# A change to a kernel

A Trainium2 kernel in raw Bass. Each change is traced through the code before it is run; then its result is given, and at the end why.

## The inputs

From the reference program:

~~~python
D_MODEL = 1024
BATCH = 1
SEQ = 256
DEPTH = 1
CHUNK = 64
EPS = 1e-6
RWKV_HEAD = 64
RWKV_HEADS = 8
RWKV_WIDTH = RWKV_HEADS * RWKV_HEAD
DECAY_LORA = 64
ICLR_LORA = 64
GATE_LORA = 128
GN_EPS = 64e-5
MLSTM_HEADS = 4
MLSTM_DK = 64
MLSTM_DV = 128
MLSTM_QK = MLSTM_HEADS * MLSTM_DK
MLSTM_WIDTH = MLSTM_HEADS * MLSTM_DV
CONV_WIDTH = 4
GATE_SOFTCAP = 15.0
MIX_WIDTH = RWKV_WIDTH + MLSTM_WIDTH
RWKV_COLS = 3 * RWKV_WIDTH + DECAY_LORA + ICLR_LORA + GATE_LORA
MLSTM_COLS = 2 * MLSTM_QK + 2 * MLSTM_WIDTH + 2 * MLSTM_HEADS
IN_COLS = RWKV_COLS + MLSTM_COLS
N_GROUPS = 4
EXPERTS_PER_GROUP = 8
N_EXPERTS = N_GROUPS * EXPERTS_PER_GROUP
TOP_K = 2
D_EXPERT = 256
DEPTH_2 = 2
N_EVEN = (DEPTH_2 + 1) // 2
N_ODD = DEPTH_2 // 2
GLA_HEADS = 4
GLA_DK = 64
GLA_DV = 128
GLA_RANK = 16
GLA_TAU = 16.0
GLA_CHUNK = 64
GLA_QK = GLA_HEADS * GLA_DK
GLA_V = GLA_HEADS * GLA_DV
SWA_HEADS = 8
SWA_KV_HEADS = 2
SWA_HEAD_DIM = 64
SWA_GROUP = SWA_HEADS // SWA_KV_HEADS
WINDOW = 128
def setup_inputs(seed=0):
    out = dict(first_inputs(seed))
    for name, value in second_inputs(seed + 1).items():
        if name != "x":
            out[name + "_2"] = value
    return out
def setup_inputs(seed=0):
    import zlib
    import numpy as np
    out = dict(_drawn_inputs(seed))
    spreads = {}
    factors = {'ada_b': 4.535,
     'mix_norm_w': 8.0,
     'rwkv_w_up': 25.304,
     'rwkv_k_k': 200.0,
     'rwkv_k_a': 4.478,
     'rwkv_gn_w': 64.0,
     'rwkv_gn_b': 200.0,
     'mlstm_conv_b': 200.0,
     'mlstm_i_b': 64.0,
     'mlstm_hn_w': 64.0,
     'ffn_norm_w': 34.528,
     'moe_b_group': 64.0,
     'moe_b_router': 64.0,
     'final_norm_w': 2.718,
     'gla_b_gate_2': 8.0,
     'gla_norm_w_2': 23.933,
     'attn_sinks_2': 200.0,
     'rwkv_w0': 8.0,
     'mlstm_conv_w': 8.0,
     'mlstm_f_b': 8.0,
     'ada_b_2': 2.956,
     'rel_bias_2': 20.594,
     'pool_scale_2': 5.947}
    for name, (base, spread) in spreads.items():
        noise = np.random.default_rng([zlib.crc32(name.encode()), seed]).standard_normal(out[name].shape)
        drawn = base * np.exp(spread * noise) if base else spread * noise
        out[name] = __import__('jax').numpy.asarray(drawn.astype(out[name].dtype))
    for name, factor in factors.items():
        out[name] = (out[name] * factor).astype(out[name].dtype)
    return out
~~~

## The kernel

This version passes the check below. Parts that the changes do not touch are left out, as marked.

~~~python
from contextlib import ExitStack
import concourse.bass as bass
from concourse import mybir
F32 = mybir.dt.float32
BF16 = mybir.dt.bfloat16
F32R = mybir.dt.float32r
I32 = mybir.dt.int32
ALU = mybir.AluOpType
ACT = mybir.ActivationFunctionType
AX_X = mybir.AxisListType.X
P = 128
D = 1024
# ... lines 13 to 15 left out
CH = 64
# ... lines 17 to 25 left out
RING = 8
CAP = 15.0
NG, EG = 4, 8
QE = 4
QUADS = NE // QE
CAPQ = P // QE
# ... lines 32 to 53 left out
STEP = {
# ... lines 55 to 65 left out
    "pn.row": 1,
    "pp.band": 24,
    "w.shift": 24,
# ... lines 69 to 76 stand in the diff
    "r.sqrt": 11,
    "r.sig": 10,
    "r.u": 2,
    "r.kt": 7,
# ... lines 81 to 94 left out
    "l1.sd1": 8,
    "l1.sd0": 4,
    "l0.sd1": 8,
# ... lines 98 to 111 stand in the diff
    "n.v": 11, "w.prmc": 1, "w.gb": 2, "w.pre": 2, "m.conv": 16, "m.rows": 23, "m.z": 32, "m.pt": 38, "m.ss":
    48, "m.s": 50,  "r.sq": 2,    "r.pend": 13, "r.bh": 14,
    "r.bend": 15, "r.q": 18, "r.bon": 19, "i.done": 56, "y.sub0": 3, "y.var0": 6, "y.done0": 10, "y.sub1": 13,
# ... lines 115 to 122 stand in the diff
    "l1.ss1": 3, "l1.xn1": 4, "l1.mod": 4, "l1.vh": 6, "l1.v": 8, "l1.x0": 12, "z.ss0": 2,
    "l1.x1": 16, "z.ss1": 4, "z.out1": 5, "n.t": 4, "w.prm": 1, "w.if": 2, "m.bc": 1, "m.sc0": 2, "m.sc1": 3,
    "m.num": 4,       "o.t": 8, "q.t": 4,
    "e.lgt": 1, "e.rt": 2, "e.rank": 3, "bn.t": 4, "bg.lr": 1, "bg.z": 2, "bg.at0": 3, "bg.tr": 5, "bg.ds": 6, "bg.o": 7, "bs.s0": 1,
    "bs.tr0": 7, "bs.o0": 13, "bs.o": 14, "l0.t": 4,  "pp.mm": 4, "l1.t": 4,
}
class Counter:
    def __init__(self, eng, sem, n=0):
        self.eng, self.sem, self.n = eng, sem, n
    def link(self, ins):
        self.n += 1
        ins.then_inc(self.sem, 1)
        self.eng.wait_ge(self.sem, self.n)
    def mark(self, ins):
        self.n += 1
        ins.then_inc(self.sem, 1)
    def at(self, name):
        assert STEP[name] == self.n, (name, self.n)
def program(nc, A, out):
    ctx = ExitStack()
    with ctx:
# ... lines 144 to 147 left out
        ps = ctx.enter_context(nc.psum_tensor("ps", [P, 8, 512], F32))
        x_sb = sb("x_sb", [P, TT, D])
        def sb_twice(name, shape):
            whole = sb(name, shape)
# ... lines 152 to 163 left out
        def area(kb, words):
            return arena[:, int(kb * KB):int(kb * KB) + words]
        def area_r(kb, words):
            return arena_r[:, int(kb * KB):int(kb * KB) + words]
        u = area(0, 14 * 256).rearrange("p (i t) -> p i t", t=SEQ)
# ... lines 169 to 176 stand in the diff
        convraw = area(42, 4 * 259).rearrange("p (i t) -> p i t", i=4)
        rbuf = area(50, 1024).rearrange("p (a n) -> p a n", a=TT)
        ubuf = area(54, 1024).rearrange("p (a n) -> p a n", a=TT)
        xn = area(50, 2048).rearrange("p (a n) -> p a n", a=TT)
        state = area(58, 2048).rearrange("p (c i v) -> p c i v", c=4, i=4)
# ... lines 182 to 187 left out
        grk = hT[:, :, :].rearrange("p k t -> p (k t)").rearrange("p (g h s) -> p g h s", g=4, h=4)
        dtmp = sb("dtmp", [P, 512])
        ident = sb("ident", [P, P])
        ones = sb("ones", [P, P])
        headsel = sb("headsel", [P, 2])
        masks = sb("masks", [P, 8, P])
# ... lines 194 to 198 left out
        m_ak, m_rb, m_causal = masks[:, 5, :], masks[:, 2, :], masks[:, 6, :]
# ... lines 200 to 223 left out
        v = {s: sem("v_" + s) for s in "c n w m r i s p y o q e f bn bp bg bs bo l0 pn pp l1 z".split()}
        a = {s: sem("a_" + s) for s in "c n w m r i s o q e f bn bp bg bs bo l0 pn l1 z".split()}
        g = {s: sem("g_" + s) for s in "c n m r y q f bn bp bg pp".split()}
        t = {s: sem("t_" + s) for s in "n w m r i o q e bn bg bs bo l0 pn pp l1".split()}
# ... lines 228 to 234 left out
        t_ada, t_as, t_u, t_ds, t_y, t_out = (sem(n) for n in ("t_ada", "t_as", "t_u", "t_ds", "t_y", "t_out"))
        tmp_slot = (6, 7, 0, 5, 1, 4, 3)
# ... lines 237 to 243 stand in the diff
        mcol = area(28, 128).rearrange("p (a n) -> p a n", a=TT)
        mem = area(28.5, 8).rearrange("p (a n) -> p a n", a=TT)
# ... lines 246 to 269 left out
        both = dtmp[:, :].rearrange("p (i s) -> p i s", i=4)
# ... lines 271 to 312 left out
        swm = area(18, 64)
        f2 = lambda kb: area(kb, 512).rearrange("p (i t) -> p i t", i=2)
# ... lines 315 to 321 stand in the diff
        ggn = area(38, GLA_DV)
        gsq = area(78, 1024).rearrange("p (a n) -> p a n", a=TT)
# ... lines 324 to 374 left out
        iF, iA, iB, iC, iD, iQ = (scratch(i) for i in range(6))
# ... lines 376 to 379 left out
        def chunk2(x):
            return x.rearrange("p i (c s) -> p i c s", s=CH)
        def bank_of(step, gi):
            return (4 * step + gi) % 8
        def bank4(step, gi):
            return ps[:, bank_of(step, gi), :].rearrange("p (h s) -> p h s", h=4)
        def blocks(step, gi):
# ... lines 387 to 396 stand in the diff
            ("M", iC, iQ, 1, 3, ("a", 1)),
            ("M", iD, iC, 2, None, ("a", 2)),
            ("M", iC, iD, None, None, ("v", 7)),
            ("M", iA, iQ, 3, 7, ("a", 3)),
            ("M", iB, iA, 4, None, ("a", 4)),
            ("M", iC, iQ, 5, 8, ("v", 8)),
            ("T", iQ, None, None, 9, ("a", 5)),
# ... lines 404 to 452 left out
        def g_rstd(pool, c, st, tt):
            pool.wait_ge(v[st], STEP[f"{st}.ss{tt}"])
# ... lines 455 to 473 left out
        def a_norm(act, st, shift, scale, after=None, between=None, meanwhile=None, out=hT, hi=None, bank=0):
# ... lines 475 to 483 left out
        def a_norm_out(act, c, st, shift, scale, meanwhile=None, out=hT, hi=None, bank=0):
            if meanwhile:
                meanwhile(c)
            act.wait_ge(v[st], STEP[st + ".mod"])
# ... lines 488 to 496 left out
        def v_mean(dve, c, st, tt):
            dve.wait_ge(a[st], STEP[f"{st}.sq{tt}"])
# ... lines 499 to 521 left out
        def v_residual_norm(dve, c, st, gate, base, ready, nst, shift, scale, mod=None, out=hT, together=False, bank=0):
# ... lines 523 to 535 left out
        def v_norm(dve, st, shift, scale, mod=None, meanwhile=None):
# ... lines 537 to 544 left out
        def v_norm_out(dve, c, st, shift, scale, mod=None, out=hT, bank=0):
# ... lines 546 to 561 left out
        def t_norm(pe, st, after=None, between=None, bank=0):
# ... lines 563 to 565 left out
            for tt in range(TT):
# ... lines 567 to 569 left out
                for k in range(KT):
                    o = (k % 2) * 256 + tt * P
                    src = xn[:, tt, k::8] if st == "n" else xn[:, tt, P * k:P * k + P]
# ... lines 573 to 583 left out
        def down_in(sp, i, f):
            q = ITEMS[i][1]
            home = down_w[:, :, f, :] if i not in DOWN_HOME else gu_w[:, DOWN_HOME[i], :, D * f:D * f + D]
            src = A["moe_w_down"][0][QE * q:QE * q + QE].rearrange("e (p h) n -> p e h n", h=2)
            sp.dma_start(home, src[:, :, f, :]).then_inc(moe_in[4 + f], 16)
# ... lines 589 to 593 left out
        def main_half_in(sp, i, half, blocks=range(QE)):
# ... lines 595 to 605 left out
        def over_half_in(pool, i, half):
# ... lines 607 to 609 left out
            rows = A[("moe_w_gate", "moe_w_up")[half]][0].rearrange("e (p t) n -> (e p) (t n)", p=P)
# ... lines 611 to 615 left out
        def over_down_in(pool, i):
# ... lines 617 to 621 left out
            rows = A["moe_w_down"][0].rearrange("e (p h) n -> (e p) (h n)", h=2)
# ... lines 623 to 667 left out
        def sp_tail(sp):
            gv_chunk(sp, 12)
            sp.wait_ge(bias_out, 16)
            sp.dma_start(scratch_d.rearrange("h (q l) -> h q l", q=P)[:, 1:P, :],
                         scratch_d[:, 0:384].unsqueeze(1).to_broadcast([SWA_H, P - 1, 384])).then_inc(bias_out, 16)
# ... lines 673 to 689 left out
            sp.wait_ge(g["y"], STEP["y.free"])
# ... lines 691 to 694 left out
            sp.wait_ge(g["y"], STEP["y.const"])
# ... lines 696 to 730 left out
        def sp_block2(sp):
            for i, (kind, c0) in enumerate(stream2):
                if i >= RING:
                    first = 0 if i == RING else 4 * (i - RING) + 4
# ... lines 735 to 755 left out
            sp.wait_ge(g["bp"], STEP["bp.zero"])
# ... lines 757 to 804 left out
        def _(sp):
# ... lines 806 to 808 left out
            for i, (kind, n) in enumerate(stream):
# ... lines 810 to 816 left out
                if kind == "ada":
                    vec, q = n // 4, n % 4
                    src = A["ada_w"][0].rearrange("(p t) n -> p t n", t=8)[:, 2 * q:2 * q + 2, vec * D:(vec + 1) * D]
                    sp.dma_start(dst.rearrange("p (t n) -> p t n", t=2), src).then_inc(ring_in[i % RING], 16)
                else:
                    src = A["w_in"][0].rearrange("(p t) n -> p t n", t=8)[:, :, 256 * n:256 * n + 256]
                    sp.dma_start(dst.rearrange("p (t n) -> p t n", t=8), src).then_inc(ring_in[i % RING], 16)
# ... lines 824 to 844 left out
        def _(pool):
# ... lines 846 to 929 left out
            for rows in (slice(0, 64), slice(64, 128)):
                k(nc.gpsimd.tensor_copy(ident64[rows, :], ident[rows, rows]))
            c.at("c.masks")
            c = Counter(pool, g["m"])
            pool.wait_ge(v["m"], STEP["m.ss"])
            c.link(nc.gpsimd.tensor_tensor(small[:, 8:16], small[:, 8:16], nhalf[:, 0:8], ALU.pow))
            c.at("m.rs")
# ... lines 937 to 944 stand in the diff
            pool.wait_ge(ada_done, 48)
            pool.wait_ge(v["r"], STEP["r.kmod"])
            c.link(nc.gpsimd.tensor_tensor(rkp[:, :, :], u[:, 0:4, :], kmod[:, :, :], ALU.mult))
            c.link(nc.gpsimd.tensor_tensor(rkp[:, :, :], rkp[:, :, :], rk_c.unsqueeze(2).to_broadcast([P, 4, SEQ]), ALU.mult))
            c.at("r.rkp")
            pool.wait_ge(a["r"], STEP["r.exp"])
            c.link(nc.gpsimd.tensor_tensor(kh[:, :, :], kmod[:, :, :], pinv[:, :, :], ALU.mult))
# ... lines 952 to 1001 left out
            g_rstd(pool, cn, "bn", 1)
            for tt in range(TT):
                pool.wait_ge(v["f"], STEP[f"f.ss{tt}"])
                cf.link(nc.gpsimd.tensor_tensor(f_var[tt], f_var[tt], nhalf[:, 0:1], ALU.pow))
                cf.at(f"f.rstd{tt}")
            c = Counter(pool, g["bp"])
# ... lines 1008 to 1014 stand in the diff
            c.link(nc.gpsimd.iota(pcnti, pattern=[[1, 16]], base=1, channel_multiplier=0))
            c.link(nc.gpsimd.tensor_copy(pcnt, pcnti))
            for gi in range(4):
                c.link(nc.gpsimd.tensor_scalar(short[:, gi, :], pcnt, float(2 ** (gi + 1)), 0.5 ** (gi + 1), ALU.min, ALU.mult))
            c.at("bp.len")
            c = Counter(pool, g["bg"])
            pool.wait_ge(v["bg"], STEP["bg.ss"])
# ... lines 1022 to 1037 left out
            pool.wait_ge(v["bo"], STEP["bo.len"])
# ... lines 1039 to 1041 left out
            pool.wait_ge(v["bo"], STEP["bo.x1"])
# ... lines 1043 to 1046 left out
        def a_mlp_loop(act, layer):
# ... lines 1048 to 1055 left out
            def chunk(m, j, first=False, last=False):
# ... lines 1057 to 1061 left out
                for r in range(2):
                    s_ = 4 * (j % 2) + 2 + r
                    act.wait_ge(mlp_in[s_], ring2_n[s_] + 64 * layer + 16 * (m + j // 2) + 16)
                    nc.scalar.copy(mlp_hi[s_], ring[:, s_, :]).then_inc(a_w2, 1)
# ... lines 1066 to 1077 left out
        def a_w1_hi(act, layer, m, j, parts=(0, 1)):
            for r in parts:
                s_ = 4 * (j % 2) + r
                act.wait_ge(mlp_in[s_], ring2_n[s_] + 64 * layer + 16 * (m + j // 2) + 16)
                nc.scalar.copy(mlp_hi[s_], ring[:, s_, :]).then_inc(a_w1, 1)
        def a_hT_hi(act, st, hi, half):
            act.wait_ge(v[st], STEP[st + (".vh", ".v")[half]])
            k = 4 * half
            nc.scalar.copy(hi[:, k:k + 4, :], hT[:, k:k + 4, :]).then_inc(a_hi, 1)
# ... lines 1087 to 1095 left out
        def a_squares_t(act, layer, m, j, tt):
            act.wait_ge(t_ft, 16 * layer + 4 * m + 2 * j + tt + 1)
            nc.scalar.copy(fact_hi[:, tt], ps[:, 6 + tt, :].rearrange("p (f n) -> p f n", f=4)).then_inc(a_ft, 1)
# ... lines 1099 to 1128 left out
        def v_chunk(dve, layer, m, j, first=False, last=False, pieces=()):
# ... lines 1130 to 1159 left out
        def t_mlp_loop(pe, layer):
            def up(m, j, tt, first=False):
# ... lines 1162 to 1164 left out
                for k in range(KT):
# ... lines 1166 to 1169 left out
                    tok, cols = slice(P * tt, P * tt + P), slice(512 * (k % 4), 512 * (k % 4) + 512)
# ... lines 1171 to 1223 left out
        def mod3_rows(pe):
            pe.wait_ge(v_ada2, ADA1 + 32)
            for vec in range(2):
                for h in range(2):
                    rows = slice(64 * vec + 32 * h, 64 * vec + 32 * h + 32)
# ... lines 1229 to 1231 left out
        def t_zero(pe):
            for j in range(4):
                for q in range(4):
                    ins = nc.tensor.matmul(ps[:, j, P * q:P * q + P], zeros_b, zeros_b, start=True, stop=True,
                                           skip_group_check=True)
            return ins
        @block.scalar
        def _(act):
# ... lines 1240 to 1252 left out
            act.wait_ge(g["c"], STEP["c.zeros"])
# ... lines 1254 to 1284 left out
            nc.scalar.copy(ebc, ps[0:SWA_H, 4, 0:384]).then_inc(a_bias, 1)
# ... lines 1286 to 1300 left out
            def a_row(j):
                act.wait_ge(t_gv, 4 * j + 4)
                nc.scalar.copy(gv_row[j], ps[:, gv_bank[j], :]).then_inc(a_gv, 1)
# ... lines 1304 to 1318 left out
            act.wait_ge(v["r"], STEP["r.scan"])
            c.link(nc.scalar.activation(pcum[:, :, :], cum[:, :, :], ACT.Exp, scale=-DECAY))
            c.link(nc.scalar.activation(pinv[:, :, :], cum[:, :, :], ACT.Exp, scale=DECAY))
            c.at("r.exp")
            act.wait_ge(t["r"], STEP["r.gu"])
            c.link(nc.scalar.copy(gtok[:, :, :], ps[:, 0:2, :]))
            c.at("r.gtok")
            act.wait_ge(t["r"], STEP["r.vt"])
            c.link(nc.scalar.copy(vtok[:, :, :], ps[:, 2:4, :]))
# ... lines 1328 to 1340 stand in the diff
            c.link(nc.scalar.copy(kend_t[:, :, :], ps[:, 4:6, :]))
            c.at("r.tok")
            a_row(2)
            c = Counter(act, a["i"])
            for step, src, dst in INV_A:
                for gi in range(4):
                    act.wait_ge(t["i"], 4 * src + gi + 1)
# ... lines 1348 to 1363 left out
            for tt in range(TT):
                if tt:
                    group_root(1)
                tok = slice(P * tt, P * tt + P)
# ... lines 1368 to 1375 left out
            act.wait_ge(g["y"], STEP["y.const"])
# ... lines 1377 to 1420 left out
            act.wait_ge(v["bn"], STEP["bn.v"])
            act.wait_ge(g["bp"], STEP["bp.zero"])
# ... lines 1423 to 1451 left out
            c.at("bg.ln")
            copied(1)
            act.wait_ge(v["bg"], STEP["bg.scan"])
            c.link(nc.scalar.activation(eb[:, :, :], nb2[:, :, :], ACT.Exp, scale=-1.0 / 16))
# ... lines 1456 to 1465 stand in the diff
            c.at("bg.ket")
            c = Counter(act, a["bs"])
            def out_hi_copy(q):
                act.wait_ge(ring2[(9 + q) % RING], 32)
                c.link(nc.scalar.copy(out_hi[q], ring[:, (9 + q) % RING, :]))
                c.at(f"bs.hi{q}")
            for i in range(4, 9):
# ... lines 1473 to 1475 left out
                if i == 6:
                    act.wait_ge(t["bg"], STEP["bg.o"])
                    out_hi_copy(0)
                    act.wait_ge(v["bg"], STEP["bg.ss"])
# ... lines 1480 to 1485 left out
            def exp_part(part):
                act.wait_ge(v["bs"], STEP[f"bs.sub{part}"])
# ... lines 1488 to 1493 left out
            def weights_t(j):
                act.wait_ge(t["bs"], STEP["bs.tr0"] + j)
                c.link(nc.scalar.copy(p_t[:, 4 * j:4 * j + 4, :], ps[:, bs_bank[j], :].rearrange("p (j q) -> p j q", j=4)))
            ch = Counter(act, a["bo"])
            def out_t(k):
                act.wait_ge(t["bo"], k // 2 + 1)
# ... lines 1500 to 1563 left out
        def _(dve):
# ... lines 1565 to 1649 left out
            dve.wait_ge(a["m"], STEP["m.exp"])
            dve.wait_ge(g["c"], STEP["c.masks"])
# ... lines 1652 to 1663 left out
            den, rec = small[:, 16:24], small[:, 24:32]
# ... lines 1665 to 1681 left out
            dve.wait_ge(g["m"], STEP["m.rs"])
# ... lines 1683 to 1691 left out
            nc.vector.tensor_copy(c2_b, ccol[:, 8:16].unsqueeze(2).to_broadcast([P, 8, 32])).then_inc(v_fin, 1)
# ... lines 1693 to 1724 left out
            dve.wait_ge(a["r"], STEP["r.exp"])
# ... lines 1726 to 1749 left out
            dve.wait_ge(a["r"], STEP["r.tok"])
            for step, (kind, src, arg, dst) in enumerate(INV_V):
                for gi in range(4):
                    if src is not None:
                        dve.wait_ge(t["i"], 4 * src + gi + 1)
                    if kind == "whole":
                        ins = nc.vector.tensor_tensor(dst[:, gi], bank4(src, gi), m4(arg), ALU.mult)
                    elif kind == "mask":
                        ins = nc.vector.tensor_tensor(dst[:, gi], blocks(src, gi), m4(arg[:, 0:64]), ALU.mult)
                    elif kind == "maskF":
                        if step == V_A16:
                            dve.wait_ge(a["i"], gi + 1)
                        ins = nc.vector.tensor_tensor(dst[:, gi], iF[:, gi], m4(arg[:, 0:64]), ALU.mult)
# ... lines 1763 to 1770 stand in the diff
            c.at("i.done")
            c = Counter(dve, v["s"])
            dve.wait_ge(g["r"], STEP["r.zero"])
# ... lines 1774 to 1846 left out
            dve.wait_ge(g["y"], STEP["y.const"])
# ... lines 1848 to 1896 left out
            dve.wait_ge(g["y"], STEP["y.const"])
# ... lines 1898 to 1912 left out
            first = small[:, 4:6]
            second = small[:, 6:8]
# ... lines 1915 to 1997 left out
            def final_var(tt):
                dve.wait_ge(a["f"], STEP[f"f.sq{tt}"])
# ... lines 2000 to 2002 left out
            def both_var(tt):
                dve.wait_ge(a["bn"], STEP[f"bn.sq{tt}"])
# ... lines 2005 to 2007 left out
            def both_out(tt):
                dve.wait_ge(g["bn"], STEP[f"bn.rstd{tt}"])
# ... lines 2010 to 2034 left out
            dve.wait_ge(a["bg"], STEP["bg.ln"])
# ... lines 2036 to 2040 left out
            dve.wait_ge(a["bg"], STEP["bg.exp"])
            dve.wait_ge(a["bp"], 2)
# ... lines 2043 to 2045 left out
            c.link(nc.vector.tensor_copy(gdec[:, :, :], chunk2(eb)[:, :, :, CH - 1]))
            c.link(nc.vector.tensor_tensor(chunk2(kend2), chunk2(kg), gdec[:, :, :].unsqueeze(3).to_broadcast([P, 2, NC, CH]),
                                           ALU.mult))
            c.at("bg.kend")
            for n in range(8, 14):
                mod1_step(dve, n)
# ... lines 2052 to 2061 stand in the diff
            dve.wait_ge(t["bg"], STEP["bg.ds"])
            dve.wait_ge(g["bp"], STEP["bp.zero"])
            for ch in range(NC - 1):
                for hh in range(2):
                    q, e = slice(64 * hh, 64 * hh + 64), slice(P * hh, P * hh + P)
# ... lines 2067 to 2071 left out
            for i in (4, 5):
                dve.wait_ge(a["bp"], i + 1)
# ... lines 2074 to 2084 left out
            dve.wait_ge(g["bg"], STEP["bg.rs"])
# ... lines 2086 to 2099 left out
            for q in range(3):
                dve.wait_ge(a["bs"], STEP[f"bs.hi{q}"])
# ... lines 2102 to 2115 left out
            for j in range(6):
                dve.wait_ge(t["bs"], STEP["bs.s0"] + j)
# ... lines 2118 to 2127 left out
            def out_lo(cb, k):
                dve.wait_ge(a["bo"], k // 2 + 1)
# ... lines 2130 to 2134 left out
            dve.wait_ge(a["bs"], STEP["bs.es"])
# ... lines 2136 to 2140 left out
            dve.wait_ge(a["bs"], STEP["bs.hi3"])
            c.link(trailing(nc.vector, ring_lo[:, 12 % RING, :], ring[:, 12 % RING, :], out_hi[3]))
            for tt in range(TT):
                dve.wait_ge(t["bs"], STEP["bs.o0"] + tt)
# ... lines 2145 to 2152 left out
            dve.wait_ge(g["bp"], STEP["bp.len"])
            c.link(nc.vector.reciprocal(short[:, :, :], short[:, :, :]))
            c.at("bo.len")
            v_residual_norm(dve, c, "bo", gate2[0][:, :], 4, lambda j: dve.wait_ge(t_bout, j + 1), "l0", *mod_of[1],
                            mod=lambda _: v_w1_lo(dve, 0, 0, 0, (0,)), together=True)
# ... lines 2158 to 2191 left out
            v_residual_norm(dve, cp, "pp", gate2[2][:, :], 0, lambda j: dve.wait_ge(t["pp"], j + 1), "l1", *mod_of[3],
                            mod=last_mod, together=True, bank=4)
# ... lines 2194 to 2216 left out
        def _(pe):
            pe.wait_ge(g["c"], STEP["c.ident"])
            def mod_rows(vec):
                for q in range(4):
                    loaded(pe, ("ada", 4 * vec + q))
                    w = slot(("ada", 4 * vec + q)).rearrange("p (t m k) -> p t k m", t=2, k=KT)
                    for r in range(2):
                        for h in range(2):
                            quad = slice(64 * r + 32 * h, 64 * r + 32 * h + 32)
                            ins = nc.tensor.matmul(ps[quad, 4 + vec, :].rearrange("p (k m) -> p k m", k=4), c1_b[:, 2 * q + r, :],
                                                   w[:, r, 4 * h:4 * h + 4, :], start=q == 0, stop=q == 3,
                                                   skip_group_check=True)
# ... lines 2229 to 2238 left out
            pe.wait_ge(g["c"], STEP["c.zeros"])
# ... lines 2240 to 2243 left out
            def hT_wait(k):
                if k in (0, 1, 4, 5):
                    pe.wait_ge(v["n"], STEP["n.mod"] + 1 + (0, 1, 4, 5).index(k))
# ... lines 2247 to 2287 left out
            pe.wait_ge(v["m"], STEP["m.rows"])
# ... lines 2289 to 2319 left out
            pe.wait_ge(v["m"], STEP["m.ss"])
# ... lines 2321 to 2326 left out
            def gv(n):
                vec, q = n // 4, n % 4
                pe.wait_ge(gv_in[n % 4], gv_base[n % 4] + 16 * (n // 4 + 1))
                for r in range(2):
                    for h in range(2):
                        quad = slice(64 * r + 32 * h, 64 * r + 32 * h + 32)
                        ins = nc.tensor.matmul(ps[quad, gv_bank[vec], :], c2_b[:, 2 * q + r, :],
                                               gv_home[n][:, D * r + 512 * h:D * r + 512 * h + 512], start=q == 0, stop=q == 3,
                                               skip_group_check=True)
# ... lines 2336 to 2351 left out
            for i in range(4):
                for j in range(2):
                    o, rows = (i % 2) * 256, slice(64 * j, 64 * j + 64)
# ... lines 2355 to 2358 left out
            pe.wait_ge(v["r"], STEP["r.sq"])
# ... lines 2360 to 2379 left out
            pe.wait_ge(g["r"], STEP["r.rkp"])
            pe.wait_ge(a["r"], STEP["r.vtok"])
# ... lines 2382 to 2394 left out
            pe.wait_ge(v["r"], STEP["r.bend"])
            to_tokens(bend, 6, "r.bt")
            gv(10)
            pe.wait_ge(g["r"], STEP["r.kend"])
# ... lines 2399 to 2423 stand in the diff
                    return nc.tensor.matmul(o, lhs[rows, gi, hh], vtok[rows, tt, 64 * h:64 * h + 64], start=True, stop=True)
                return nc.tensor.matmul(o, lhs[rows, gi, hh], rhs[rows, gi, hh], start=True, stop=True)
            for step, (kind, lhs, rhs, need_a, need_v, free) in enumerate(INV_T):
                if step == 1:
                    pe.wait_ge(a["r"], STEP["r.tok"])
                    pe.wait_ge(g["c"], STEP["c.masks"])
                for g0 in (0, 2):
                    if need_a is not None:
                        pe.wait_ge(a["i"], 4 * need_a + g0 + 2)
                    if need_v is not None:
                        pe.wait_ge(v["i"], 4 * need_v + g0 + 2)
# ... lines 2435 to 2442 stand in the diff
                        block(step, kind, lhs, rhs, g0 + 1, 1, hh)
                    for hh in range(4):
                        first = block(step, kind, lhs, rhs, g0, 1, hh)
                        second = block(step, kind, lhs, rhs, g0 + 1, 0, hh)
                        if hh == 3:
                            c.mark(first)
                            c.mark(second)
            def mixer_out(tt, parts):
                for i in parts:
                    cols = slice(P * i, P * i + P)
                    for hf in range(2):
                        ch = 2 * tt + hf
                        nc.tensor.matmul(ps[CH * hf:CH * hf + CH, 4 + tt, cols], ar[:, i, 1, CH * ch:CH * ch + CH],
# ... lines 2456 to 2464 stand in the diff
            between = {(0, 2): lambda: gv(12), (1, 0): lambda: gv(13), (1, 1): lambda: gv(14), (1, 2): lambda: gv(15),
                       (2, 0): lambda: mixer_out(0, (0,)), (2, 1): lambda: mixer_out(0, (1,)),
                       (2, 2): lambda: mixer_out(0, (2,)), (3, 0): lambda: mixer_out(0, (3,))}
            def meanwhile(ch, step):
                if (ch, step) in between:
                    between[ch, step]()
            pe.wait_ge(v["i"], STEP["i.done"])
            pe.wait_ge(g["r"], STEP["r.zero"])
            for ch in range(NC):
                r0, tt = CH * (ch % 2), ch // 2
                rows, toks = slice(r0, r0 + CH), slice(CH * ch, CH * ch + CH)
                if ch:
                    pe.wait_ge(v["s"], 5 * ch)
                    for i in range(4):
                        ins = nc.tensor.matmul(ps[rows, 0, P * i:P * i + P], ar[:, i, 0, toks], state[:, ch, i, :],
                                               start=True, stop=True)
                    ins.then_inc(t_as, 1)
# ... lines 2482 to 2488 stand in the diff
                if ch < NC - 1:
                    pe.wait_ge(a["s"], ch + 1)
                    for i in range(4):
                        cols = slice(P * i, P * i + P)
                        nc.tensor.matmul(ps[:, 2, cols], bend_t[rows, tt, cols], ubuf[rows, tt, cols], start=True, stop=False)
                        ins = nc.tensor.matmul(ps[:, 2, cols], kend_t[rows, tt, cols], vtok[rows, tt, cols],
# ... lines 2495 to 2535 left out
            for k in range(KT):
                rows = slice(64 * (k % 2), 64 * (k % 2) + 36)
                ins = nc.tensor.matmul(ps[rows, 7, 0:256], w_rt[:, k, :], hT[:, k, :], start=k < 2, stop=k >= KT - 2,
                                       skip_group_check=True)
# ... lines 2540 to 2543 left out
            pe.wait_ge(g["y"], STEP["y.const"])
# ... lines 2545 to 2551 left out
            pe.wait_ge(g["c"], STEP["c.masks"])
# ... lines 2553 to 2580 left out
            def gate_up(i, half):
# ... lines 2582 to 2588 left out
                for k in range(KT):
# ... lines 2590 to 2593 left out
                    for j in range(QE):
                        rows = slice(CAPQ * j, CAPQ * j + CAPQ)
# ... lines 2596 to 2608 left out
            def down(i):
# ... lines 2610 to 2616 left out
                for f in range(2):
                    down_landed(pe, i, f)
                    for h in range(2):
                        for j in range(QE):
                            rows = slice(CAPQ * j, CAPQ * j + CAPQ)
                            ins = nc.tensor.matmul(ps[rows, 6 + h, :], tb[:, P * f + CAPQ * j:P * f + CAPQ * j + CAPQ],
                                                   down_row(i, j)[:, D * f + 512 * h:D * f + 512 * h + 512], start=f == 0, stop=f == 1,
                                                   skip_group_check=True)
                    ins.then_inc(t_dn, 1)
            def scatter(i):
# ... lines 2627 to 2630 left out
                for part, y in enumerate((y_hi, y_lo)):
                    if part:
                        pe.wait_ge(v_ye, 2 * i + 2)
                    for tt in range(TT):
                        for h in range(2):
                            ins = nc.tensor.matmul(ps[:, 2 * tt + h, :], owns[:, P * tt:P * tt + P], y[:, 512 * h:512 * h + 512],
                                                   start=i == 0 and part == 0, stop=i == NI - 1 and part == 1,
                                                   skip_group_check=True)
# ... lines 2639 to 2680 left out
            pe.wait_ge(v["bn"], STEP["bn.v"])
            pe.wait_ge(a["bn"], STEP["bn.a"])
            pe.wait_ge(par2_in, 16 * 7)
            def projection(i):
                pe.wait_ge(ring2[i % RING], 16 * (i // RING + 1))
                if i >= 2:
                    pe.wait_ge(a["bp"], i - 1)
                if i in (6, 7):
                    pe.wait_ge(v["bp"], i - 5)
# ... lines 2690 to 2710 left out
            pe.wait_ge(a["bg"], STEP["bg.glr"])
            for i in range(2):
                ins = nc.tensor.matmul(ps[:, 1, 256 * i:256 * i + 256], w_gg[:, P * i:P * i + P], glr_t, start=True, stop=True)
            c.mark(ins)
            c.at("bg.z")
            projection(1)
            projection(2)
            pe.wait_ge(v_ada2, 8)
# ... lines 2719 to 2729 stand in the diff
            pe.wait_ge(v["bg"], STEP["bg.kend"])
            for tt in range(TT):
                for i in range(2):
                    ins = nc.tensor.transpose(ps[:, 0, 256 * tt + P * i:256 * tt + P * i + P], kend2[:, i, P * tt:P * tt + P], ident[:, :])
            c.mark(ins)
            c.at("bg.tr")
            projection(4)
            pe.wait_ge(a["bg"], STEP["bg.ket"])
            pe.wait_ge(v["bg"], STEP["bg.at"])
            pe.wait_ge(v_fin, 1 + FIN[1, 2])
            for ch in range(NC - 1):
                rows, tt = slice(CH * (ch % 2), CH * (ch % 2) + CH), ch // 2
# ... lines 2742 to 2748 left out
            pe.wait_ge(v["bg"], STEP["bg.state"])
# ... lines 2750 to 2765 left out
            pe.wait_ge(a["bp"], STEP["bp.a"])
# ... lines 2767 to 2786 left out
            def out_products(k0):
                for j in range(4):
                    for k in range(k0, k0 + 4):
                        if j == 0 and k % 2 == 0:
                            pe.wait_ge(v["bo"], k // 2 + 1)
                        cols = slice(D * (k % 2) + 512 * (j % 2), D * (k % 2) + 512 * (j % 2) + 512)
                        tok = slice(P * (j // 2), P * (j // 2) + P)
# ... lines 2794 to 2799 left out
            for j in range(6):
                if j % 2 == 0:
                    pe.wait_ge(a["bs"], STEP[f"bs.exp{j // 2}"])
# ... lines 2803 to 2809 left out
            pe.wait_ge(a["bs"], STEP["bs.pt0"])
# ... lines 2811 to 2815 left out
            pe.wait_ge(a["bs"], STEP["bs.pt"])
# ... lines 2817 to 2823 left out
            pe.wait_ge(v["bg"], STEP["bg.lo"])
            out_products(0)
            pe.wait_ge(v["bs"], STEP["bs.y"])
# ... lines 2827 to 2834 left out
            for k in range(KT):
# ... lines 2836 to 2838 left out
                if k % 4 == 3:
                    c.mark(ins)
# ... lines 2841 to 2847 stand in the diff
                ins = nc.tensor.matmul(ps[:, 6 + k // 4, o:o + P], xn[:, 1, P * k:P * k + P], band1[:, k // 2, :],
                                       start=False, stop=True, skip_group_check=True)
                if k % 4 == 3:
                    c.mark(ins)
# ... lines 2852 to 2890 left out
def kernel(**inputs):
# ... lines 2892 to 2897 left out
    for name in _INS + ["hots"]:
        a = distance_buckets() if name == "hots" else _np.ascontiguousarray(inputs[name])
        arrays[f"in_{name}_dram"] = a
        A[name] = nc.dram_tensor(f"in_{name}_dram", a.shape, _mybir.dt.from_np(a.dtype), kind="ExternalInput").ap()
# ... lines 2902 to 2905 left out
~~~

## The check

Each version is built for the chip and then run in the instruction-level simulator with its race detector on. The run must end, and the outputs must be finite and agree with the reference within bounds. A version can fail by a data race, a semaphore race, a deadlock, NaN or inf, wrong values, a read of memory that it has not written, or a refusal by the build. The simulator fills memory that was never written with NaN and refuses most reads of bytes that still belong to an earlier tile.

## Change 1, to the kernel above

~~~diff
--- before.py
+++ after.py
@@ -69,8 +69,7 @@
     "w.mod": 27,
     "r.kmod": 8,
     "r.scan": 6,
-    "r.tok": 21,
-    "r.pad": 19,
+    "r.tok": 17,
     "r.vtok": 15,
     "r.gtok": 14,
     "r.exp": 13,
@@ -98,14 +97,14 @@
     "l0.sd0": 4,
     "q.sd1": 8,
     "q.sd0": 4,
-    "c.ident": 7, "c.zeros": 22, "n.rstd0": 1, "n.rstd1": 2, "c.masks": 49, "m.rs": 1, "r.zero": 9, "r.rkp": 5, "r.kh": 6, "r.kend": 7,   "y.free": 2, "y.const": 12,   "f.rstd0": 1,
-    "bn.rstd0": 1, "f.rstd1": 2, "bn.rstd1": 2, "bp.zero": 4, "bp.len": 10, "bg.rs": 1,
+    "c.ident": 7, "c.zeros": 22, "n.rstd0": 1, "n.rstd1": 2, "c.masks": 49, "m.rs": 1, "r.zero": 7, "r.rkp": 3, "r.kh": 4, "r.kend": 5,   "y.free": 2, "y.const": 12,   "f.rstd0": 1,
+    "bn.rstd0": 1, "f.rstd1": 2, "bn.rstd1": 2, "bp.zero": 3, "bp.len": 9, "bg.rs": 1,
       "c.sig": 1, "n.sq0": 1, "n.sq1": 2, "n.row0": 3, "n.row1": 4, "n.a": 8, "w.col7": 1, "w.col8": 2,
     "m.lf": 4, "w.col9": 3, "m.sig": 5, "w.col10": 4, "w.col11": 5, "m.exp": 7, "w.col12": 6, "w.col0": 7,
     "w.col1": 8, "w.col2": 9, "w.col3": 10, "w.col4": 11, "w.col5": 12, "w.col6": 13,
          "i.a": 40, "o.hT0": 4, "o.hT1": 8,
       "q.a": 12, "e.lgt": 1, "e.expg": 2, "e.expd": 3, "f.sq0": 1, "bn.sq0": 1, "f.sq1": 2, "bn.sq1":
-    2, "bn.a": 6, "bg.glr": 1, "bg.zb": 3, "bg.ln": 6, "bg.exp": 8, "bg.pad": 10, "bg.ket": 11, "bp.a": 13,
+    2, "bn.a": 6, "bg.glr": 1, "bg.zb": 3, "bg.ln": 6, "bg.exp": 8, "bg.ket": 9, "bp.a": 13,
     "bs.hi0": 1, "bs.hi1": 2, "bs.hi2": 3, "bs.exp0": 11, "bs.exp1": 15, "bs.pt0": 17, "bs.exp2": 21, "bs.es": 22, "bs.pt": 26, "bs.hi3": 27, "bo.hT": 4,
       "l0.a": 12,
     "l1.a": 12,   "n.ss0": 1, "n.ss1": 2, "n.xn0": 3, "n.xn1": 4, "n.mod": 7, "n.vh": 9,
@@ -115,8 +114,8 @@
     "y.var1": 16, "y.done1": 20, "o.gate": 1, "o.x0": 5, "q.ss0": 1, "q.xn0": 2, "o.x1": 9, "q.ss1": 3,
     "q.xn1": 4, "q.mod": 4, "q.vh": 6, "q.v": 8, "e.lgt": 1, "e.g": 4, "e.d": 22, "e.cw": 31, "e.mk": 32, "e.pick": 52, "e.rk": 56, "f.mod": 2, "f.x0": 6,
     "f.w0": 7, "f.ss0": 8, "f.x1": 13, "f.w1": 14, "f.ss1": 15, "f.n1": 18, "bn.ss0": 1, "bn.xn0": 2, "f.own1": 23, "bn.ss1": 3,
-    "bn.xn1": 4, "bn.mod": 4, "bn.vh": 6, "bn.v": 8, "bg.scan": 4, "bg.kt": 6, "bg.kend": 8, "bg.at": 10,
-    "bg.state": 22, "bg.ss": 26, "bg.y": 31, "bg.lo": 34, "bs.sub0": 6, "bs.sub1": 11, "bs.sub2": 16, "bs.den": 20, "bs.y": 23, "bo.lo":
+    "bn.xn1": 4, "bn.mod": 4, "bn.vh": 6, "bn.v": 8, "bg.scan": 4, "bg.kt": 6, "bg.kend": 8, "bg.at": 12,
+    "bg.state": 24, "bg.ss": 28, "bg.y": 33, "bg.lo": 36, "bs.sub0": 6, "bs.sub1": 11, "bs.sub2": 16, "bs.den": 20, "bs.y": 23, "bo.lo":
     4, "bo.len": 5, "bo.x0": 9, "l0.ss0": 1, "l0.xn0": 2, "bo.x1": 13, "l0.ss1": 3, "l0.xn1": 4, "l0.mod": 4,
     "l0.vh": 6, "l0.v": 8, "l0.x0": 12, "pn.ss0": 1, "pn.xn0": 2, "l0.x1": 16, "pn.ss1": 3, "pn.xn1": 4,
         "pp.x0": 5, "l1.ss0": 1, "l1.xn0": 2, "pp.x1": 9,
@@ -169,8 +168,6 @@
         grb = area(0, 16 * 128).rearrange("p (g h s) -> p g h s", g=4, h=4)
         lakv = area(8, 1024).rearrange("p (a n) -> p a n", a=TT)
         ar = area(14, 2048).rearrange("p (i k t) -> p i k t", i=4, k=2)
-        bhz = area(22, 2048).rearrange("p (h t) -> p h t", h=8)
-        khz = area(30, 2048).rearrange("p (h t) -> p h t", h=8)
         vtok = area(38, 1024).rearrange("p (a n) -> p a n", a=TT)
         bend_t = area(42, 1024).rearrange("p (a n) -> p a n", a=TT)
         kend_t = area(46, 1024).rearrange("p (a n) -> p a n", a=TT)
@@ -237,7 +234,7 @@
         def tmp(i):
             s_ = tmp_slot[i // 2]
             return ring[:, s_, 1024 * (i % 2):1024 * (i % 2) + 1024].rearrange("p (i t) -> p i t", i=4)
-        lw, cum, av, pcum, pinv, kn, kx, sq, kmod, bh, kh, bend, kend, rkp = (tmp(i) for i in range(14))
+        lw, cum, av, pcum, pinv, kn, kx, sq, kmod, bh, bend, kh, kend, rkp = (tmp(i) for i in range(14))
         ysq = ring[:, 6, 0:1024].rearrange("p (a n) -> p a n", a=TT)
         yterm = ring[:, 7, 0:1024].rearrange("p (a n) -> p a n", a=TT)
         mz = area(22, 4 * 384).rearrange("p (h n) -> p h n", h=4)
@@ -315,7 +312,6 @@
         zb, az, nb2, eb, enb, kend2 = (f2(kb) for kb in (40, 42, 44, 46, 48, 50))
         ket = area(52, 512).rearrange("p (a n) -> p a n", a=TT)
         at = area(54, 1024).rearrange("p (a h t) -> p a h t", a=TT, h=4)
-        ktz = area(58, 1024).rearrange("p (h t) -> p h t", h=4)
         sg_state = area(64, 2048).rearrange("p (c i v) -> p c i v", c=4, i=2)
         qg, kg = f2(72), f2(74)
         gdec = area(76, 8).rearrange("p (i c) -> p i c", i=2)
@@ -387,10 +383,10 @@
             return ps[:, bank_of(step, gi), 0:256].rearrange("p (h s) -> p h s", h=4)
         INV_T = [
             ("F", None, None, None, None, None),
-            ("G", bhz, 0, None, None, None),
-            ("G", khz, 0, None, None, ("a", 0)),
-            ("G", bhz, 1, None, None, ("v", 0)),
-            ("G", khz, 1, None, None, ("v", 1)),
+            ("G", bh, 0, None, None, None),
+            ("G", kh, 0, None, None, ("a", 0)),
+            ("G", bh, 1, None, None, ("v", 0)),
+            ("G", kh, 1, None, None, ("v", 1)),
             ("V", iD, None, None, 1, ("v", 4)),
             ("M", iB, iA, None, 2, ("v", 5)),
             ("M", iA, iB, None, 2, ("v", 6)),
@@ -937,8 +933,6 @@
             c = Counter(pool, g["r"])
             pool.wait_ge(bias_out, 16)
             pool.wait_ge(v["m"], STEP["m.s"])
-            c.link(nc.gpsimd.memset(bhz[:, :, :], 0.0))
-            c.link(nc.gpsimd.memset(khz[:, :, :], 0.0))
             pool.wait_ge(v["w"], STEP["w.shift"])
             pool.wait_ge(t["n"], STEP["n.t"])
             c.link(nc.gpsimd.memset(state[:, :, :, :], 0.0))
@@ -1008,7 +1002,6 @@
             pool.wait_ge(v["bn"], STEP["bn.v"])
             pool.wait_ge(t["bn"], STEP["bn.t"])
             c.link(nc.gpsimd.memset(gate2[3][:, :], 0.0))
-            c.link(nc.gpsimd.memset(ktz[:, :, :], 0.0))
             c.link(nc.gpsimd.memset(kz[:, :, :, :], 0.0))
             c.link(nc.gpsimd.memset(sg_state[:, :, :, :], 0.0))
             c.at("bp.zero")
@@ -1328,13 +1321,6 @@
             c.at("r.vtok")
             a_row(0)
             a_row(1)
-            act.wait_ge(g["r"], STEP["r.kh"])
-            c.link(nc.scalar.copy(khz[0:64, 0::2, :], kh[0:64, :, :]))
-            c.link(nc.scalar.copy(khz[64:128, 1::2, :], kh[64:128, :, :]))
-            act.wait_ge(v["r"], STEP["r.bh"])
-            c.link(nc.scalar.copy(bhz[0:64, 0::2, :], bh[0:64, :, :]))
-            c.link(nc.scalar.copy(bhz[64:128, 1::2, :], bh[64:128, :, :]))
-            c.at("r.pad")
             act.wait_ge(t["r"], STEP["r.bt"])
             c.link(nc.scalar.copy(bend_t[:, :, :], ps[:, 6:8, :]))
             act.wait_ge(t["r"], STEP["r.kt"])
@@ -1456,10 +1442,6 @@
             c.link(nc.scalar.activation(enb[:, :, :], nb2[:, :, :], ACT.Exp, scale=1.0 / 16))
             c.at("bg.exp")
             copied(2)
-            act.wait_ge(v["bg"], STEP["bg.kt"])
-            c.link(nc.scalar.copy(ktz[0:64, 0::2, :], kg[0:64, :, :]))
-            c.link(nc.scalar.copy(ktz[64:128, 1::2, :], kg[64:128, :, :]))
-            c.at("bg.pad")
             copied(3)
             act.wait_ge(t["bg"], STEP["bg.tr"])
             c.link(nc.scalar.copy(ket[:, :, :], ps[:, 0, :].rearrange("p (a n) -> p a n", a=2)))
@@ -1763,8 +1745,8 @@
                     elif kind == "ident":
                         ins = nc.vector.tensor_tensor(dst[:, gi], iB[:, gi], m4(ident64), ALU.add)
                     elif kind == "lakv":
-                        ins = nc.vector.tensor_copy(lakv[:, gi // 2, 256 * (gi % 2):256 * (gi % 2) + 256],
-                                                    ps[:, bank_of(src, gi), 0:256])
+                        ins = nc.vector.tensor_copy(lakv[:, gi // 2, :].rearrange("p (h e n) -> p e h n", h=4, e=2)[:, gi % 2],
+                                                    blocks(src, gi))
                     else:
                         ins = nc.vector.tensor_tensor(dst[:, gi], dst[:, gi], blocks(src, gi), ALU.add)
                     c.link(ins)
@@ -2052,10 +2034,11 @@
             for part in (1, 2):
                 finished(1, part, 3 + part)
             dve.wait_ge(g["bp"], STEP["bp.len"])
+            dve.wait_ge(t["bg"], STEP["bg.at0"] + 1)
             for tt in range(TT):
-                dve.wait_ge(t["bg"], STEP["bg.at0"] + tt)
-                c.link(nc.vector.tensor_tensor(at[:, tt], ps[:, 2 + tt, :].rearrange("p (h t) -> p h t", h=4),
-                                               m_rb.unsqueeze(1).to_broadcast([P, 4, P]), ALU.mult))
+                for e in range(2):
+                    c.link(nc.vector.tensor_tensor(at[:, tt, e::2], ps[:, 2 + e, 256 * tt:256 * tt + 256].rearrange("p (h t) -> p h t", h=2),
+                                                   m_rb.unsqueeze(1).to_broadcast([P, 2, P]), ALU.mult))
             c.at("bg.at")
             for n in range(14, 19):
                 mod1_step(dve, n)
@@ -2399,25 +2382,23 @@
             to_tokens(kend, 4, "r.kt")
             gv(11)
             c = Counter(pe, t["i"])
-            pe.wait_ge(a["r"], STEP["r.pad"])
+            pe.wait_ge(v["r"], STEP["r.q"])
             pe.wait_ge(v["w"], STEP["w.mod"])
             pe.wait_ge(a_gv, 3)
             pe.wait_ge(v_fin, 1 + FIN[0, 0])
-            def whole(step, gi, lhs, rhs):
+            def whole(step, gi, lhs, rhs, hh):
                 tok = slice(P * (gi // 2), P * (gi // 2) + P)
-                for hh in range(4):
-                    h = 4 * (gi % 2) + hh
-                    ins = nc.tensor.matmul(bank4(step, gi)[:, hh], lhs[:, h, tok], ar[:, h // 2, rhs, tok], start=True, stop=True)
-                c.mark(ins)
+                q = slice(64 * (gi % 2), 64 * (gi % 2) + 64)
+                return nc.tensor.matmul(bank4(step, gi)[:, hh], lhs[q, hh, tok], ar[q, hh, rhs, tok], start=True, stop=True)
             def block(step, kind, lhs, rhs, gi, ch, hh):
-                tt, h = gi // 2, 4 * (gi % 2) + hh
-                rows = slice(CH * ch, CH * ch + CH)
+                tt, h = gi // 2, 2 * hh + gi % 2
+                rows, q = slice(CH * ch, CH * ch + CH), slice(64 * (gi % 2), 64 * (gi % 2) + 64)
                 tok = slice(P * tt + CH * ch, P * tt + CH * ch + CH)
                 o = ps[rows, bank_of(step, gi), CH * hh:CH * hh + CH]
                 if kind == "F":
-                    return nc.tensor.matmul(o, ar[:, h // 2, 0, tok], bhz[:, h, tok], start=True, stop=True)
+                    return nc.tensor.matmul(o, ar[q, hh, 0, tok], bh[q, hh, tok], start=True, stop=True)
                 if kind == "G":
-                    return nc.tensor.matmul(o, lhs[:, h, tok], ar[:, h // 2, rhs, tok], start=True, stop=True)
+                    return nc.tensor.matmul(o, lhs[q, hh, tok], ar[q, hh, rhs, tok], start=True, stop=True)
                 if kind == "T":
                     return nc.tensor.matmul(o, lhs[rows, gi, hh], ident64[rows, :], start=True, stop=True)
                 if kind == "V":
@@ -2435,8 +2416,11 @@
                     if free is not None:
                         pe.wait_ge({"a": a, "v": v}[free[0]]["i"], 4 * free[1] + g0 + 2)
                     if kind == "G" and rhs == 1:
-                        whole(step, g0, lhs, rhs)
-                        whole(step, g0 + 1, lhs, rhs)
+                        for hh in range(4):
+                            first = whole(step, g0, lhs, rhs, hh)
+                            second = whole(step, g0 + 1, lhs, rhs, hh)
+                        c.mark(first)
+                        c.mark(second)
                         continue
                     for hh in range(4):
                         block(step, kind, lhs, rhs, g0, 0, hh)
@@ -2456,9 +2440,9 @@
                                          state[:, ch, i, :], start=True, stop=False, skip_group_check=True)
                     for h in (2 * i, 2 * i + 1):
                         hc = slice(64 * h, 64 * h + 64)
-                        nc.tensor.matmul(ps[:, 4 + tt, hc], grb[:, 2 * tt + h // 4, h % 4, :], ubuf[:, tt, hc],
+                        nc.tensor.matmul(ps[:, 4 + tt, hc], grb[:, 2 * tt + h % 2, h // 2, :], ubuf[:, tt, hc],
                                          start=False, stop=False, skip_group_check=True)
-                        ins = nc.tensor.matmul(ps[:, 4 + tt, hc], grk[:, 2 * tt + h // 4, h % 4, :], vtok[:, tt, hc],
+                        ins = nc.tensor.matmul(ps[:, 4 + tt, hc], grk[:, 2 * tt + h % 2, h // 2, :], vtok[:, tt, hc],
                                                start=False, stop=True, skip_group_check=True)
                 if 3 in parts:
                     ins.then_inc(t_y, 1)
@@ -2482,7 +2466,7 @@
                     meanwhile(ch, 0)
                 pe.wait_ge(v["s"], 5 * ch + 1)
                 for h in range(8):
-                    ins = nc.tensor.matmul(ps[rows, 1, 64 * h:64 * h + 64], iQ[rows, 2 * tt + h // 4, h % 4, :],
+                    ins = nc.tensor.matmul(ps[rows, 1, 64 * h:64 * h + 64], iQ[rows, 2 * tt + h % 2, h // 2, :],
                                            rbuf[rows, tt, 64 * h:64 * h + 64], start=True, stop=True)
                 ins.then_inc(t_u, 1)
                 meanwhile(ch, 1)
@@ -2719,11 +2703,12 @@
             for part in (1, 2):
                 finish(part, 3 + part, mod1_acc)
             projection(3)
-            pe.wait_ge(a["bg"], STEP["bg.pad"])
+            pe.wait_ge(v["bg"], STEP["bg.kt"])
             for tt in range(TT):
                 tok = slice(P * tt, P * tt + P)
                 for h in range(GLA_H):
-                    ins = nc.tensor.matmul(ps[:, 2 + tt, P * h:P * h + P], ktz[:, h, tok], qg[:, h // 2, tok], start=True, stop=True)
+                    q, o = slice(64 * (h % 2), 64 * (h % 2) + 64), 256 * tt + P * (h // 2)
+                    ins = nc.tensor.matmul(ps[:, 2 + h % 2, o:o + P], kg[q, h // 2, tok], qg[q, h // 2, tok], start=True, stop=True)
                 c.mark(ins)
                 if tt == 0:
                     c.at("bg.at0")
@@ -2841,7 +2826,7 @@
             for k in range(KT):
                 o = P * (k % 4)
                 nc.tensor.matmul(ps[:, 6 + k // 4, o:o + P], xn[:, 0, P * k:P * k + P], band0[:, k // 2, 1, :],
-                                 start=True, stop=False, skip_group_check=True)
+                                 start=k % 4 == 0, stop=False, skip_group_check=True)
             pe.wait_ge(v["pn"], STEP["pn.xn1"])
             for k in range(KT):
                 o = P * (k % 4)
~~~

### Trace

1. The diff in order.
   - STEP: `r.tok` 21 to 17, `r.pad` gone; g r counts minus 2; `bp.zero` and `bp.len` minus 1; `bg.ket` 9; v bg counts from `bg.at` on plus 2.
   - `bhz` (22 KB), `khz` (30 KB) and `ktz` (58 KB) dropped.
   - `tmp` order becomes `bh, bend, kh, kend`.
   - INV_T names `bh`/`kh`. Pool memsets and ACT pad copies removed.
   - DVE `lakv` copy reshaped; `at` product split by head parity.
   - PE `whole`/`block` contract over 64 rows with a new head order; the first wait becomes v `r.q`; `whole` pairs are interleaved.
   - `mixer_out` and the `iQ` product are reindexed.
   - GLA scores use banks 2 and 3 by parity, after v `bg.kt`.
   - The pooling `start` flag becomes `k % 4 == 0` in banks 6 and 7.

2. Counts. Pool r: state memset 1, two rkp products 3, kh 4, kend 5, zero 7 (9 less 2). Pool bp: memsets of gate2[3], kz and sg_state give 3; iota, copy and four products give 9. ACT r: exp 13, gtok 14, vtok 15, bend_t 16, kend_t 17. ACT bg: exp 8, ket 9. DVE bg: kend 8, four `at` products give 12, and state 24, ss 28, y 33, lo 36 are each two higher. All asserts and waits agree.

3. Who orders the new PE reads of `bh`, `kh`, `ar`? The old PE waited on `r.pad`, which covered v `r.bh` 14 and g `r.kh`. Now `pe.wait_ge(v["r"], STEP["r.q"])` asks for 18, above bh 14 and bend 15. For `kh`, `pe.wait_ge(g["r"], STEP["r.kend"])` stands before `to_tokens(kend...)`, 5 against kh 4, each linked. Both are ordered. Could waiting for 18 hang? v r runs bend 15, q 18, bon 19; DVE's wait on a `r.tok` comes later, and `r.tok` needs only `r.kt`, issued before this wait. No cycle is visible.

4. Placement. `tmp_slot` gives bh (9) slot 1 high, bend (10) slot 4 low, kh (11) slot 4 high, kend (12) slot 3 low. The old kh was slot 4 low, the old bend slot 4 high. bh and kh are now live until inverse steps 3 and 4, where before they died at the pad copies. Does a `scratch(i)` buffer or an arriving load land on them? The lines defining `scratch` and `gv_home` are left out. The swap moves the longer-lived kh out of 4 low and puts there bend, which ends at its transpose before `r.tok`. The printed lines show no overwrite. This stays open but without evidence of a fault.

5. Head mapping. gi = 2*tt + e, h = 2*hh + e. For gi=0, hh=0: head 0, partitions 0-63, pair 0. For gi=1, hh=0: head 1, partitions 64-127, pair 0. For gi=3, hh=3: head 7, tt=1, pair 3. The old `bhz[64:128, 1::2]` held odd heads in the high half, so the 64-row contraction gives the same sum without the zero rows. Operands `lhs[q, hh, tok]` and `ar[q, hh, rhs, tok]` start on the same partition, 0 or 64.

6. Consumers. V uses `vtok[..., 64*h]` with the new h. `lakv` viewed as `(h e n) -> e h n` at e = gi % 2 receives [128, 4, 64] from `blocks(src, gi)`; gi=1, hh=2 lands at column 64*5, head 5. `iQ[rows, 2*tt + h%2, h//2]`, `grb` and `grk` all index as written: head 5 is gi 1, hh 2. Masks are shared by heads. Intermediate M steps use the same gi, hh on both operands, T steps on `lhs`. The mapping is consistent.

7. Row tiles. The Trainium skill's PSUM page says TensorE writes from different row tiles of one tiling mode into one bank and quadrant collide unless software synchronizes them. Inverse banks are (4*step+gi)%8, so in F, G and whole an even bank receives only row tile 0 and an odd bank only row tile 64. First trip step 0: gi 0 bank 0 from rows 0-63, gi 1 bank 1 from rows 64-127. Step 3: banks 4 and 5. Step 4, gi 2 and 3: banks 2 and 3. Step 5 (V) reuses banks 4-7, last written in step 3, and waits `("v", 4)` for their evacuation. No two row tiles meet.

8. Marks in `whole`: `first` is the fourth matmul of bank g0, `second` that of g0+1, marked in issue order, and matmuls complete in order per the TensorE page. A DVE reader of bank g0 meets PE still in g0+1 only. Clean.

9. GLA. Banks: h=0 and 2 from rows 0-63 go to bank 2, h=1 and 3 to bank 3; columns 256*tt + 128*(h//2), the last ending at 512. DVE must not read bank 2 after tt=0 while PE writes tt=1: it now waits at0+1 = 4, both marks. `at[:, tt, e::2]` is [128, 2, 128], matching the source and mask. PE waits v `bg.kt` 6; kend's products are 7 and 8, so qg and kg occupy 5 and 6. Later bank users wait `bg.at` 12. The dropped ACT wait on kt guarded only its copies; ket still waits `bg.tr`. PE's waits on v `bn.v` and a `bn.a` before the projections are unchanged, so the bank's earlier readers remain covered.

10. Pooling. With `start` on every k, k=1 would clear bank 6's bits, so the later accumulating matmul on k=0 columns would replace the sum. New: k=0 clears the whole bank and writes columns 0-127; k=1, 2, 3 find clear bits and overwrite. Then band1 adds in all four blocks, k=4 the same in bank 7. The Trainium skill's PSUM page gives exactly this idiom for groups sharing a bank with disjoint columns. Does stale data enter? No, the bits are clear for columns 128-511 when k=1..3 write. Any change in values moves towards the intended sum.

11. Reuse of removed areas: state at 58 KB keeps its memset with both waits before it; 22-38 KB and ktz's place lose writers and readers only. No printed reader of `bhz`, `khz` or `ktz` remains. The operands are fp32 SBUF as before, so no new dtype mix.

12. Weighing: no printed line yields a fault. The riskiest access is PE's direct read of `bh` and `kh` during the inverse; its write side is closed by the waits on `r.q` and `r.kend`, while its overwrite side rests on left-out homes. The expected result is a pass, with a race or wrong values through an aliasing scratch buffer as the residual risk.

Verdict before the run: it passes the check (chance of passing: 82 in 100).

### Result

The version passed the check. It also gave the right result on a Trainium2 chip.

## Why change 1 passed

A near version failed with a data race:

~~~text
PsumBankConflict: PSUM bank conflict (core 0): DVE READ(ps) and the earlier PE WRITE(ps) both use PSUM bank 2, partitions 0-31, and nothing orders them: the earlier instruction is PE instruction #2789 and engine DVE is only synchronized with PE instructions through #2786.
Prior Instruction I-7424 :  PE Matmult out=[dt.float32@ps_set+1408:[[4096, 128], [1, 128]]] in=[dt.float32@arena_set+18816:[[23296, 64], [1, 128]], dt.float32@arena_set+19328:[[23296, 64], [1, 128]]] start_tensor_calc=True stop_tensor_calc=True tile_size=(64, 128) tile_position=(0, 0) 
[cut]
~~~

From that version to this one:

~~~diff
--- before.py
+++ after.py
@@ -2035,6 +2035,6 @@
                 finished(1, part, 3 + part)
             dve.wait_ge(g["bp"], STEP["bp.len"])
+            dve.wait_ge(t["bg"], STEP["bg.at0"] + 1)
             for tt in range(TT):
-                dve.wait_ge(t["bg"], STEP["bg.at0"] + tt)
                 for e in range(2):
                     c.link(nc.vector.tensor_tensor(at[:, tt, e::2], ps[:, 2 + e, 256 * tt:256 * tt + 256].rearrange("p (h t) -> p h t", h=2),
~~~

The change splits the GLA scores by head parity. PE now writes `ps[:, 2 + h % 2, o:o + P]`, so both `tt` trips write bank 2 and bank 3, where each trip used to have its own bank. The mark after `tt` 0 therefore no longer means that bank 2 is free of PE writes.

The line that holds is `dve.wait_ge(t["bg"], STEP["bg.at0"] + 1)`. It asks for 4, the second mark, before the first read.

The near version waits inside the loop for `STEP["bg.at0"] + tt`, which is 3 on the first trip, and then reads bank 2. Its message names the open write. `ps_set+1408` is 384 past bank 2's start at 1024, so `o` is 256 + 128, which is `tt` 1, `h` 2. The inputs agree: 18816 and 19328 are each 384 past the starts of `qg` and `kg`. DVE is synchronized only through #2786, and the write is #2789, the third product of `tt` 1.

The columns differ from those DVE reads at `tt` 0. The rule is per bank and quadrant: the message states the bank and partitions 0-31, and the Trainium skill's PSUM page says that disjoint columns still collide.

The trace in hindsight. Step 9 decided it: it names the hazard of DVE reading bank 2 while PE writes `tt` 1, and closes it with the wait for 4.

One detail in step 9 is false: "kend's products are 7 and 8". Count 7 is the `tensor_copy` into `gdec`; only 8 is the product into `kend2`.

Step 4 places `bh` and `kh` correctly but left open whether another buffer or load lands on them, because the lines of `scratch` and `gv_home` are left out. The passing run, with its race detector, and the right chip result show no harmful overlap in those runs. Step 9's placing of `qg` and `kg` at 5 and 6 also rests on left-out lines.

To carry over. When a change regroups matmul outputs so that several loop trips share a PSUM bank and quadrant, check that the reader waits for the last trip that writes there, even if its own columns were finished earlier, or that PE waits for the reader before the next such trip writes.
